# A change to a kernel

A Trainium2 kernel in Tile for eight cores. Each change is traced through the code before it is run; then its result is given, and at the end why.

## The inputs

From the reference program:

~~~python
D_MODEL = 1024
BATCH = 1
SEQ = 512
DEPTH = 2
N_A_LAYERS = DEPTH // 2
N_B_LAYERS = DEPTH - N_A_LAYERS
HEAD_DIM = 64
A_HEADS = D_MODEL // HEAD_DIM
A_WIDTH = A_HEADS * HEAD_DIM
B_WINDOWS = (128, 512, 2048)
B_DILATIONS = (1, 4, 16)
B_GROUPS = len(B_DILATIONS)
B_HEADS_PER_GROUP = D_MODEL // (2 * HEAD_DIM)
B_HEADS = B_GROUPS * B_HEADS_PER_GROUP
B_WIDTH = B_HEADS * HEAD_DIM
B_OUT_WIDTH = B_HEADS_PER_GROUP * HEAD_DIM
BLOCK = 128
NUM_BUCKETS = 32
MAX_DISTANCE = 2048
N_GROUPS = 4
EXPERTS_PER_GROUP = 4
N_EXPERTS = N_GROUPS * EXPERTS_PER_GROUP
TOP_K = 2
D_EXPERT = D_MODEL // 2
EPS = 1e-6
NEG = -1e30
SCALE = HEAD_DIM ** -0.5
kernel_name = "fox_dilated_yoco_hmoe"
_drawn_inputs = setup_float32
def setup_float32(seed: int = 0) -> dict:
    key = jax.random.key(0)
    ks = jax.random.split(key, 24)
    f32 = jnp.float32
    def nrm(k, shape, scale):
        return scale * jax.random.normal(k, shape, f32)
    def gain(k, shape):
        return 1.0 + 0.05 * jax.random.normal(k, shape, f32)
    res = (2 * DEPTH) ** -0.5
    return {
        "x": jax.random.normal(ks[0], (BATCH, SEQ, D_MODEL), f32),
        "a_norm": gain(ks[1], (N_A_LAYERS, D_MODEL)),
        "a_w_in": nrm(ks[2], (N_A_LAYERS, D_MODEL, 3 * A_WIDTH + A_HEADS), D_MODEL ** -0.5),
        "a_b_f": 2.0 + 0.5 * jax.random.normal(ks[3], (N_A_LAYERS, A_HEADS), f32),
        "a_q_gain": gain(ks[4], (N_A_LAYERS, HEAD_DIM)),
        "a_k_gain": gain(ks[5], (N_A_LAYERS, HEAD_DIM)),
        "a_w_out": nrm(ks[6], (N_A_LAYERS, A_WIDTH, D_MODEL), A_WIDTH ** -0.5 * res),
        "kv_norm": gain(ks[7], (D_MODEL,)),
        "kv_w": nrm(ks[8], (D_MODEL, 2 * B_WIDTH), D_MODEL ** -0.5),
        "kv_k_gain": gain(ks[9], (HEAD_DIM,)),
        "rel_bias": nrm(ks[10], (NUM_BUCKETS, B_HEADS), 0.5),
        "b_norm": gain(ks[11], (N_B_LAYERS, D_MODEL)),
        "b_w_q": nrm(ks[12], (N_B_LAYERS, D_MODEL, B_WIDTH), D_MODEL ** -0.5),
        "b_q_gain": gain(ks[13], (N_B_LAYERS, HEAD_DIM)),
        "b_w_out": nrm(ks[14], (N_B_LAYERS, B_OUT_WIDTH, D_MODEL), B_OUT_WIDTH ** -0.5 * res),
        "ffn_norm": gain(ks[15], (DEPTH, D_MODEL)),
        "moe_w_group": nrm(ks[16], (DEPTH, D_MODEL, N_GROUPS), D_MODEL ** -0.5),
        "moe_b_group": nrm(ks[17], (DEPTH, N_GROUPS), 0.01),
        "moe_w_expert": nrm(ks[18], (DEPTH, D_MODEL, N_EXPERTS), D_MODEL ** -0.5),
        "moe_b_expert": nrm(ks[19], (DEPTH, N_EXPERTS), 0.01),
        "moe_w_gate": nrm(ks[20], (DEPTH, N_EXPERTS, D_MODEL, D_EXPERT), D_MODEL ** -0.5),
        "moe_w_up": nrm(ks[21], (DEPTH, N_EXPERTS, D_MODEL, D_EXPERT), D_MODEL ** -0.5),
        "moe_w_down": nrm(ks[22], (DEPTH, N_EXPERTS, D_EXPERT, D_MODEL), D_EXPERT ** -0.5 * res),
    }
def setup_float32(seed=0):
    import zlib
    import numpy as np
    out = dict(_drawn_inputs(seed))
    spreads = {}
    factors = {'a_q_gain': 4.479,
     'a_k_gain': 3.84,
     'kv_norm': 6.537,
     'kv_k_gain': 8.0,
     'b_norm': 7.496,
     'b_q_gain': 8.0,
     'moe_b_group': 6.325,
     'moe_b_expert': 7.592}
    for name, (base, spread) in spreads.items():
        noise = np.random.default_rng([zlib.crc32(name.encode()), seed]).standard_normal(out[name].shape)
        drawn = base * np.exp(spread * noise) if base else spread * noise
        out[name] = __import__('jax').numpy.asarray(drawn.astype(out[name].dtype))
    for name, factor in factors.items():
        out[name] = (out[name] * factor).astype(out[name].dtype)
    return out
def setup_inputs():
    return {k: jnp.asarray(v).astype(jnp.bfloat16) for k, v in setup_float32(0).items()}
~~~

## The kernel

This version passes the check below. Parts that the changes do not touch are left out, as marked.

~~~python
import math
from contextlib import ExitStack
import numpy as np
import ml_dtypes
from concourse import mybir, bass
F32 = mybir.dt.float32
F16 = mybir.dt.float16
BF = mybir.dt.bfloat16
ACT = mybir.ActivationFunctionType
OP = mybir.AluOpType
AX = mybir.AxisListType
G8 = [list(range(8))]
S = 512
D = 1024
EPS = 1e-6
NEG = -1e30
CAP = 96
BROW = {"0q": (0, 384, 0, False), "0k": (384, 384, 0, True), "1q": (768, 256, 1, False),
        "1k": (1024, 256, 1, True), "2q": (1280, 256, 2, False), "2k": (1536, 256, 2, True)}
BL = 1792
PIECES = ((0, 128), (128, 256), (256, 384), (384, 512))
CHUNKS = [h * 4 + j for j in range(4) for h in range(2)]
def input_shard_spec():
    e8 = (None, ("core_a", "core_b", "hbm"), None, None)
    return {"moe_w_gate": e8, "moe_w_up": e8, "moe_w_down": e8}
def _bucket(dist):
    d = np.maximum(dist, 16).astype(np.float32)
    large = 16 + (np.log(d / np.float32(16)) / np.float32(math.log(2048 / 16)) * np.float32(16)).astype(np.int32)
    large = np.minimum(large, 31)
    return np.where(dist < 16, dist, large)
def _consts():
# ... lines 32 to 41 left out
    iota = np.tile(r[None, :].astype(np.float32), (128, 1))
    oh = np.zeros((33, BL), np.float32)
    def rows(o, n, g, delta):
        step = (1, 4, 4)[g]
        ok = (delta >= 0) & ((delta <= 128) if g < 2 else (delta % 4 == 0))
        bk = np.where(ok, _bucket(np.maximum(delta, 0) * step), 32)
        oh[bk, o + np.arange(n)] = 1.0
    for name, (o, n, g, up) in BROW.items():
        m = np.arange(n)
        rows(o, n, g, m - 127 if up else n - 129 - m if g == 0 else 127 - m)
    qr = np.tile(np.array([-64.0, -1.0, 0.0])[:, None], (1, 2 * S)).astype(np.float16)
    return dict(idb=idn.astype(bf), idh=idn.astype(np.float16), cb=cb, iota=iota.astype(np.float16), oh=oh.astype(bf),
                cf=np.concatenate([tri_in, pair, idn], axis=1), qr=qr)
def kernel(tc, ins, outs):
# ... lines 56 to 59 left out
    SYNC = mybir.DependencyInfo(mybir.DependencyClass.Sync, mybir.DependencyReason.DATA)
    NOSYNC = mybir.DependencyInfo(mybir.DependencyClass.NoSync, mybir.DependencyReason.DATA)
    def after(d, *ups):
        for u in ups:
            tc.add_manual_dep(d.ins, u.ins.name, SYNC, reason="pace")
        return d
    with ExitStack() as es:
        sb = es.enter_context(tc.sbuf_pool(name="sb", bufs=1))
        wk = es.enter_context(tc.sbuf_pool(name="wk", bufs=2))
        ps = es.enter_context(tc.psum_pool(name="ps", bufs=1))
        dr = es.enter_context(tc.tile_pool(name="dr", bufs=1, space=bass.MemoryType.DRAM))
        def mmt(shape, dt=F32, name="mm"):
            return ps.tile(shape, dt, tag="mm", bufs=5, name=name)
        def tpt(shape, dt, name="tp"):
            return ps.tile(shape, dt, tag="tp", bufs=2, name=name)
        def act_t(shape, dt=F32, name="ac"):
            return ps.tile(shape, dt, tag="ac", bufs=1, name=name)
        V, A, T, P_, SP = nc.vector, nc.scalar, nc.tensor, nc.gpsimd, nc.sync
        ET = mybir.EngineType
        inorder = {ET.PE, ET.Activation, ET.DVE}
        A.preload_act_table_set("natural_log_exp_and_others")
        xt = sb.tile([128, 4, D], BF, tag="p8", name="xt")
        nrm = sb.tile([28, 128], BF, name="nrm")
        idbt = sb.tile([128, 128], BF, name="idbt")
        identb = idbt[:]
        SP.dma_start(out=idbt[:], in_=cd["idb"][:, :])
        for t in range(4):
            (SP if t > 1 else A).dma_start(out=xt[:, t], in_=x_d[t * 128:(t + 1) * 128, :])
            if t == 0:
                A.dma_start(out=nrm[0:8, :], in_=ins["a_norm"][0].rearrange("(k p) -> k p", p=128))
        wa = sb.tile([128, 8, 386], BF, tag="w9", name="wa")
        win = ins["a_w_in"][0].rearrange("(k p) e -> p k e", p=128)
        cb = sb.tile([128, 640], BF, name="cb")
        cf = sb.tile([128, 384], F32, name="cf")
# ... lines 94 to 98 left out
        identt = sb.tile([128, 128], F16, name="identt")
        ident = identt[:]
        SP.dma_start(out=identt[:], in_=cd["idh"][:, :])
        def bcast(src, n, name):
            t = sb.tile([128, n], BF, name=name)
            P_.dma_start(out=t[:], in_=src.partition_broadcast(128))
            return t
        epsb = sb.tile([128, 1], F32, name="epsb")
        P_.memset(epsb[:], EPS)
        onesf = sb.tile([128, 128], F32, name="onesf")
        P_.memset(onesf[:], 1.0)
        bfb = bcast(ins["a_b_f"][0, bass.ds(pid * 2, 2)], 2, "bfb")
        ones64 = sb.tile([128, 64], F16, name="ones64")
        P_.memset(ones64[:], 1.0)
        cumx = sb.tile([128, 4, 2, 3], F16, name="cumx")
        P_.memset(cumx[:], 1.0)
        nmx = sb.tile([128, 4, 2, 3], F16, name="nmx")
# ... lines 116 to 123 left out
        qa = sb.tile([67, 2, S], F16, name="qa")
        ka = sb.tile([67, 2, S], F16, name="ka")
        SP.dma_start(out=qa[64:67].rearrange("p h s -> p (h s)"), in_=cd["qr"][:, :])
        iotat = sb.tile([128, 128], F16, name="iotat")
        iota = iotat[:]
        rel = sb.tile([33, 3], BF, name="rel")
        P_.memset(rel[32:33, :], NEG)
        P_.dma_start(out=rel[0:32, :].unsqueeze(2), in_=ins["rel_bias"].rearrange("b (g h) -> b g h", g=3)[:, :, bass.ds(pid, 1)])
        relb = sb.tile([33, 3, 128], BF, name="relb")
        P_.tensor_copy(relb[:], rel[:].unsqueeze(2).to_broadcast([33, 3, 128]))
        brow = sb.tile([128, BL], BF, tag="hA", name="brow")
        oh = sb.tile([33, BL], BF, tag="hB", name="oh")
        P_.dma_start(out=oh[:], in_=cd["oh"][:, :])
        xloc = sb.tile([128, 512], BF, name="xloc")
# ... lines 138 to 140 left out
        fng = [sb.tile([128, 512], BF, name=f"fng{l}") for l in range(2)]
        rbias = [sb.tile([64, 20], BF, name=f"rb{l}") for l in range(2)]
        wr = [sb.tile([128, 8, 20], BF, name=f"wr{l}") for l in range(2)]
        def load_route(l, *ups):
            for h in range(2):
                after(SP.dma_start(out=fng[l][h * 64:(h + 1) * 64, :], in_=ins["ffn_norm"][l, h * 512:(h + 1) * 512].partition_broadcast(64)), *ups)
            after(SP.dma_start(out=rbias[l][:, 0:4], in_=ins["moe_b_group"][l].partition_broadcast(64)), *ups)
            after(SP.dma_start(out=rbias[l][:, 4:20], in_=ins["moe_b_expert"][l].partition_broadcast(64)), *ups)
            after(SP.dma_start(out=wr[l][:, :, 0:4], in_=ins["moe_w_group"][l].rearrange("(k p) e -> p k e", p=128)), *ups)
            after(SP.dma_start(out=wr[l][:, :, 4:20], in_=ins["moe_w_expert"][l].rearrange("(k p) e -> p k e", p=128)), *ups)
        load_route(0)
        wao = sb.tile([128, 8, D], BF, tag="r16", name="wao")
        SP.dma_start(out=wao[:], in_=ins["a_w_out"][0].rearrange("(k p) e -> p k e", p=128))
        W = {}
        def load_w(l, nm, e, *ups, parts=1, which=None):
            src = ins["moe_w_" + nm]
            n = 4 if nm == "down" else 8
            if (l, nm, e) not in W:
                W[l, nm, e] = sb.tile([128, n, D if nm == "down" else 512], BF, tag=f"w_{nm}{e}", name=f"w_{nm}{l}{e}")
            m = n // parts
            for i in which or range(parts):
                after(SP.dma_start(out=W[l, nm, e][:, i * m:(i + 1) * m], in_=src[l, e].rearrange("(k p) f -> p k f", p=128)[:, i * m:(i + 1) * m]), *ups)
        load_w(0, "gate", 0)
        load_w(0, "up", 0)
        wkv = sb.tile([128, 8, 576], BF, tag="w9", name="wkv")
        bq_v = ins["b_w_q"][0].rearrange("(k p) e -> p k e", p=128)
        kv_v = ins["kv_w"][:].rearrange("(k p) e -> p k e", p=128)
        def load_kv(parts, *ups):
            for i in parts:
                g = i % 3
                o, src, off = ((g * 128, bq_v, 0), (g * 128 + 64, kv_v, 0), (384 + g * 64, kv_v, 1536))[i // 3]
                after(SP.dma_start(out=wkv[:, :, o:o + 64], in_=src[:, :, bass.ds(pid * 64 + g * 512 + off, 64)]), *ups)
        def lnexp_rsqrt(out, in_, scale, tmp):
            A.activation(tmp, in_, ACT.Ln, bias=epsb[0:in_.shape[0], :], scale=scale)
            A.activation(out, tmp, ACT.Exp, scale=-0.5)
        oT = sb.tile([128, 8, 64], F16, name="oT")
        ng = sb.tile([128, 28], F32, name="ng")
        xT = sb.tile([128, 8, S], F16, tag="x8", name="xT")
        ssx = sb.tile([128, 4], F32, name="ssx")
        rx = sb.tile([128, 4], F32, name="rx")
        ec = sb.tile([128, 4], F32, name="ec")
        dg = sb.tile([128, 4, 128], BF, name="dg")
        v = sb.tile([128, 4, 128], F16, name="v")
        lfp = sb.tile([128, 4, 2], F32, name="lfp")
        P_.memset(lfp[:], 0.0)
        gq = sb.tile([128, 2], F32, name="gq")
        def row_sq(pp, name):
            sq = wk.tile([128, S], BF, tag="sq", name=name + "sq")
            A.activation(sq[:], pp[:], ACT.Square)
            return sq
        def row_sum(sq, extra, name):
            ssp = tpt([128, S], F32, name + "ss")
            if extra is not None:
                T.matmul(ssp[:], onesb, extra, start=True, stop=False)
            T.matmul(ssp[:], blkb, sq[:], start=extra is None, stop=True)
            return ssp
        def row_rs(ssp, half, eps, name):
            cs = slice(half * 256, half * 256 + 256)
            rk = wk.tile([128, 256], F32, tag="rk", bufs=4, name=name + "rk")
            A.activation(rk[:], ssp[:, cs], ACT.Ln, bias=epsb[:] if eps else 0.0, scale=1.0 / 64)
            A.activation(rk[:], rk[:], ACT.Exp, scale=-0.5)
            return rk
        def rs_pair(ssp, name, between):
            rk = {}
            for half in (1, 0):
                cs = slice(half * 256, half * 256 + 256)
                rk[half] = wk.tile([128, 256], F32, tag="rk", bufs=4, name=name + "rk")
                A.activation(rk[half][:], ssp[:, cs], ACT.Ln, scale=1.0 / 64)
            between()
            for half in (1, 0):
                A.activation(rk[half][:], rk[half][:], ACT.Exp, scale=-0.5)
            return rk
        def halves():
            for half in range(2):
                yield half, slice(half * 256, half * 256 + 256)
        def dummy(n, rhs, lhs=None):
            pp = tpt([128, S], F32, "warm")
            ops = [T.matmul(pp[:], ident if lhs is None else lhs, rhs, start=True, stop=True) for i in range(n)]
            return ops[0]
        with tc.manual_schedule(engines=inorder):
            idle = sb.tile([128, 512], BF, tag="t_u", name="idle")
            V.memset(idle[:], 0.0)
            dummy(5, idle[:], idle[:, 0:128])
            ng_ps = act_t([128, 28], BF, "ng_ps")
            T.transpose(ng_ps[:, 0:8], nrm[0:8, :], identb[0:8, 0:8])
            V.tensor_copy(ng[:, 0:8], ng_ps[:, 0:8])
            xps = []
            for t in range(4):
                xps.append(mmt([128, 8, 128], BF, "xtp"))
                for k in range(8):
                    T.transpose(xps[t][:, k], xt[:, t, k * 128:(k + 1) * 128], identb)
            dummy(5, idle[:], idle[:, 0:128])
            def square_x(t):
                junk = wk.tile([128, D], BF, tag="junk", bufs=1, name="junk")
                A.activation(junk[:], xt[:, t], ACT.Square, accum_out=ssx[:, t:t + 1])
# ... lines 236 to 242 left out
            square_x(3)
            pk, pv, pq = (mmt([128, S], F32, n) for n in ("pk", "pv", "pq"))
            fp = act_t([128, 4, 2], F32, "fp")
            for k in range(8):
                T.matmul(pk[:], wa[:, k, 128:256], xT[:, k], start=(k == 0), stop=(k == 7))
# ... lines 248 to 254 left out
            zf = sb.tile([128, 4, 2], F32, name="zf")
# ... lines 256 to 258 left out
            za = sb.tile([128, 8], F32, name="za")
            V.scalar_tensor_tensor(za[:], zflat, -1.0, zflat, OP.mult, OP.min)
            ze = sb.tile([128, 8], F32, name="ze")
            A.activation(ze[:], za[:], ACT.Exp)
            A.activation(ze[:], ze[:], ACT.Ln, bias=1.0)
            lf = sb.tile([128, 4, 2], F32, name="lf")
# ... lines 265 to 270 left out
            ssk = row_sum(sqk, dgf, "k")
            ng_ps2 = tpt([128, 28], BF, "ng_ps2")
            T.transpose(ng_ps2[:], nrm[:], identb[0:28, 0:28])
            V.tensor_copy(ng[:, 8:28], ng_ps2[:, 8:28])
            V.scalar_tensor_tensor(gq[:, 0:1], ng[:, 24:25], 0.125, ng[:, 25:26], OP.mult, OP.mult)
            V.scalar_tensor_tensor(gq[:, 1:2], ng[:, 26:27], 0.125, ng[:, 27:28], OP.mult, OP.mult)
            for k in range(2, 8):
                T.matmul(pq[:], wa[:, k, 0:128], xT[:, k], start=False, stop=(k == 7))
            cp = act_t([128, 4, 2], F32, "cp")
            T.matmul(cp[:], tri_f, lf[:], start=True, stop=False)
            T.matmul(cp[:], onesf[:], lfp[:], start=False, stop=True)
            rk = rs_pair(ssk, "k", lambda: None)
            sqq = row_sq(pq, "q")
            def proj_v(ts):
                for t in ts:
                    for k in range(8):
                        T.matmul(pv[:, t * 128:(t + 1) * 128], xT[:, k, t * 128:(t + 1) * 128], wa[:, k, 256:384], start=(k == 0), stop=(k == 7))
# ... lines 288 to 295 left out
            rq = rs_pair(ssq, "q", lambda: None)
            kc = tpt([3, 2, S], F16, "kc")
            for h in range(2):
                for t in range(4):
                    T.transpose(kc[:, h, t * 128:(t + 1) * 128], cumx[:, t, h], ident)
            proj_v(range(1, 2))
            fillA = xT[:, 0]
# ... lines 303 to 307 left out
            qlo = wk.tile([128, 256], F32, tag="rk", bufs=4, name="qlo")
# ... lines 309 to 314 left out
            def s_sc(t):
                N = (t + 1) * 128
                ts = slice(t * 128, N)
                for h in range(2):
                    sc = scs[t, h] = mmt([128, N], F32, "sc")
                    T.matmul(sc[:], qa[0:66, h, ts], ka[0:66, h, 0:N], start=True, stop=False)
                    T.matmul(sc[:, ts], ident, maskb, start=False, stop=True)
            def s_max(t, h):
                V.tensor_reduce(nmx[:, t, h, 2:3], scs[t, h][:], AX.X, OP.max, negate=True)
            def s_row(t):
                nt = tpt([3, 2, 128], F16, "nt")
                for h in range(2):
                    T.transpose(nt[:, h], nmx[:, t, h], ident)
                V.tensor_copy(qa[64:67, :, t * 128:(t + 1) * 128], nt[:])
            def s_exp(t):
                ts = slice(t * 128, (t + 1) * 128)
                for h in range(2):
                    st = mmt([128, t + 1, 128], F32, "st")
                    for b in range(t + 1):
                        T.matmul(st[:, b], ka[:, h, b * 128:(b + 1) * 128], qa[:, h, ts], start=True, stop=(b < t))
                    T.matmul(st[:, t], ident, maskT, start=False, stop=True)
                    pT = wk.tile([128, 4, 128], F16, tag=f"pT{h}", name="pT")
                    A.activation(pT[:, 0:t + 1], st[:], ACT.Exp)
                    pTs[t, h] = pT
            def s_pv(t):
                po = (act_t if t % 2 else tpt)([128, 2, 128], F32, "po")
                for o in (1, 0):
                    for b in range(t + 1):
                        for h in range(2):
                            hp = slice(h * 64, (h + 1) * 64)
                            T.matmul(po[hp, o], ones64[:] if o else v[:, b, hp], pTs[t, h][:, b], start=(b == 0), stop=(b == t))
                rd = wk.tile([128, 128], F32, name="rd")
                A.activation(rd[:], po[:, 1], ACT.Ln)
                A.activation(rd[:], rd[:], ACT.Exp, scale=-1.0)
                return V.tensor_tensor(oT[:, 2 * t:2 * t + 2, :].rearrange("p a b -> p (a b)"), po[:, 0], rd[:], OP.mult)
# ... lines 350 to 382 left out
        def block(outs_, sems):
            return tc.collective(replica_groups=G8, shared_outs=outs_, sems=sems)
        def send(cc, i, out, in_, **kw):
            inc = cc.remote_dma_broadcast_einops(out, in_, remote_sem=cc.sems[i], **kw)
            cc.wait_inc(cc.sems[i], inc, acquire=[out])
        def route_tiles(l):
            xg = sb.tile([128, 8, 512], F16, tag="x8", name=f"xg{l}")
            Ga = sb.tile([128, 4, 20], F32, tag="t_Ga", name=f"Ga{l}")
            return xg, Ga
        bias = {}
        bscr = dr.tile([128, BL], BF, name="bscr")
        def bias_rows(*ups):
            after(SP.dma_start(out=bscr[:], in_=brow[:]), *ups)
        def bias_tables(*ups):
            bs = bscr[:]
            for nm, (o, n, g, up) in BROW.items():
                t = sb.tile([128, n - 128], BF, name="bias" + nm)
                after(SP.dma_start(out=t[:], in_=bass.AP(bs.tensor, bs.offset + o + 127, [[BL - 1, 128], [1, n - 128]])), *ups)
                bias[nm] = t
        def out_proj(lhs, w, terms):
            pps = [mmt([128, 256], F32, f"opj{i}") for i in range(2)]
            for half, cs in halves():
                for i, src in enumerate(terms):
# ... lines 406 to 414 left out
        def bias_sums():
            for g, (o, n) in enumerate(((0, 768), (768, 512), (1280, 512))):
                for i, c0 in enumerate(range(o, o + n, n // 2)):
                    pp = mmt([128, n // 2], F32, "bb")
                    T.matmul(pp[:], relb[:, g], oh[:, c0:c0 + n // 2], start=True, stop=True)
                    A.copy(brow[:, c0:c0 + n // 2], pp[:])
        def route(cc, l, pps, h, xg, Ga, fill):
            u = sb.tile([128, 512], F16, tag="t_u", name=f"u{l}")
            ss = wk.tile([128, 2], F32, name="ss")
            marks = {}
            tp = tpt([128, 4, 128], F16, "utp")
            uT = sb.tile([128, 4, 128], F16, tag="t_uT", name=f"uT{l}")
            for half, cs in halves():
                V.tensor_tensor(u[:, cs], pps[half][:], fng[l][:, cs], OP.mult)
                send(cc, half, xg[:, :, cs], u[:, cs], repeat="R (q p) c -> S (R p) q c", sizes={"q": 8})
                junk = wk.tile([128, D], BF, tag="junk", bufs=1, name="junk2")
                A.activation(junk[:, cs], pps[half][:], ACT.Square, accum_out=ss[:, half:half + 1])
                for k in (2 * half, 2 * half + 1):
                    T.transpose(tp[:, k], u[:, k * 128:(k + 1) * 128], ident)
                dummy(1 + half, fill)
            sp = act_t([128, 1], F32, "ssp")
            for half in range(2):
                T.matmul(sp[:], pair, ss[:, half:half + 1], start=(half == 0), stop=(half == 1))
            dummy(1, fill)
            marks["u"] = V.tensor_copy(uT[:], tp[:])
            rs = wk.tile([128, 1], F32, name="rs")
            lnexp_rsqrt(rs[:], sp[:], 1.0 / D, rs[:])
            lp = act_t([64, 20], F32, "lp")
            for k in range(8):
                T.matmul(lp[:], uT[:, k % 4, (k // 4) * 64:(k // 4 + 1) * 64], wr[l][:, k], start=(k == 0), stop=(k == 7))
            dummy(6 if l == 0 else 8, fill)
            if l == 0:
                bias_sums()
                dummy(1, fill)
            Gt = sb.tile([64, 20], F32, tag="t_Gt", name=f"Gt{l}")
            A.copy(Gt[:, 18:19], rs[0:64, :])
            A.copy(Gt[:, 19:20], rs[0:64, :])
            L = wk.tile([64, 20], F32, name="L")
            V.scalar_tensor_tensor(L[:], lp[:], rs[0:64, :], rbias[l][:], OP.mult, OP.add)
            ngm = wk.tile([64, 1], F32, name="ngm")
            V.tensor_reduce(ngm[:], L[:, 0:4], AX.X, OP.max, negate=True)
            Le = L[:, 4:20].rearrange("p (g e) -> p g e", g=4)
            gmx = wk.tile([64, 4], F32, name="gmx")
            V.tensor_reduce(gmx[:], Le, AX.X, OP.max)
            ee = wk.tile([64, 4, 4], F32, name="ee")
            V.tensor_tensor(ee[:], Le, gmx[:].unsqueeze(2).to_broadcast([64, 4, 4]), OP.subtract)
            A.activation(ee[:], ee[:], ACT.Exp)
            eg = wk.tile([64, 4], F32, name="eg")
            A.activation(eg[:], L[:, 0:4], ACT.Exp, bias=ngm[:], accum_out=Gt[:, 17:18])
            gm = wk.tile([64, 4], F32, name="gm")
            V.tensor_scalar(gm[:], L[:, 0:4], ngm[:], 0.0, OP.add, OP.is_lt)
            el = wk.tile([64, 4, 4], F32, name="el")
            V.scalar_tensor_tensor(el[:], gm[:].unsqueeze(2).to_broadcast([64, 4, 4]), NEG, L[:, 4:20].rearrange("p (g e) -> p g e", g=4), OP.mult, OP.add)
            m8 = wk.tile([64, 8], F32, name="m8")
# ... lines 469 to 472 left out
            for half, cs in halves():
                (V.tensor_copy if half else A.copy)(h[:, cs], pps[half][:])
            return marks
        h1 = sb.tile([128, 512], F32, name="h1")
        oR = sb.tile([128, 8, 64], F16, name="oR")
# ... lines 478 to 484 left out
        def moe(l, xg, Ga, marks, fill):
            mine = Ga[:, :, bass.ds(pid * 2, 2)]
            m = sb.tile([128, 4, 2], BF, tag="t_m", name=f"m{l}")
            marks["g"] = V.tensor_scalar(m[:], mine, 0.0, None, OP.is_gt)
            pos = act_t([128, 4, 2], F32, "pos")
            with tc.manual_schedule(engines={ET.PE}):
                for t in range(4):
                    for w in range(t + 1):
                        T.matmul(pos[:, t], trib if w == t else onesb, m[:, w], start=(w == 0), stop=(w == t))
                dummy(2, fill)
            pm = sb.tile([128, 4, 2], F32, tag="t_pm", name=f"pm{l}")
            V.tensor_scalar(pm[:], m[:], -1000.0, 1000.0, OP.mult, OP.add)
            V.tensor_tensor(pm[:], pm[:], pos[:], OP.add)
            def gather(pm, tag):
                P1 = sb.tile([128, 4, 2, CAP], F16, tag="t_P1", name=f"P1{l}")
                pps = [mmt([128, 2, 2 * CAP], F32, f"gat{i}") for i in range(4)]
                for t in range(4):
                    for e in range(2):
                        V.tensor_scalar(P1[:, t, e], iota[:, 0:CAP], pm[:, t, e:e + 1], Ga[:, t, 18:19], OP.is_equal, OP.mult)
                    for e0, e1 in ((0, 2),) if t else ((0, 1), (1, 2)):
                        for k in range(8):
                            hf, k4 = divmod(k, 4)
                            T.matmul(pps[k // 2][:, k % 2, e0 * CAP:e1 * CAP], xg[:, hf * 4 + t, k4 * 128:(k4 + 1) * 128], P1[:, t, e0:e1].rearrange("p e c -> p (e c)"), start=(t == 0 and e0 == 0 and k % 2 == 0), stop=(t == 3 and k % 2 == 1))
                xs = sb.tile([128, 8, 2 * CAP], F16, tag=tag, name=f"xs{l}")
                for i in range(4):
                    (V.tensor_copy if i % 2 else A.copy)(xs[:, 2 * i:2 * i + 2], pps[i][:])
                return xs
            g32 = sb.tile([128, 4, 2], F32, tag="t_g32", name=f"g32{l}")
            def experts(pm, xs):
                gi = sb.tile([128, 4], F32, tag="t_gi", name=f"gi{l}")
# ... lines 515 to 517 left out
                P = sb.tile([128, 4, 2, CAP], F16, tag="t_P", name=f"P{l}")
# ... lines 519 to 522 left out
                PT = sb.tile([CAP, 2, S], F16, tag="t_PT", name=f"PT{l}")
                for e in range(2):
                    cs = slice(e * CAP, (e + 1) * CAP)
                    pg, pu = mmt([128, 4, CAP], F32, "pg"), mmt([128, 4, CAP], F32, "pu")
                    for w, pp in ((W[l, "gate", e], pg), (W[l, "up", e], pu)):
                        for j in range(4):
                            for k in range(8):
                                marks["ffn"] = T.matmul(pp[:, j], w[:, k, j * 128:(j + 1) * 128], xs[:, k, cs], start=(k == 0), stop=(k == 7))
                    sg = wk.tile([128, 4, CAP], F32, tag="sg", name="sg")
                    marks["silu"] = A.activation(sg[:], pg[:], ACT.Silu)
                    hid = wk.tile([128, 4, CAP], BF, tag="hid", bufs=3, name="hid")
                    V.tensor_tensor(hid[:], sg[:], pu[:], OP.mult)
                    hids.append(hid)
                    tp = tpt([CAP, S], F16, "pttp")
                    for t in range(4):
                        T.transpose(tp[:, t * 128:(t + 1) * 128], P[:, t, e], ident)
                    (A.copy if e else V.tensor_copy)(PT[:, e], tp[:])
                return hids, PT
            def finisher(hids, PT, part, put):
                y = sb.tile([CAP, 2, 2, 512], BF, tag="t_y", name=f"y{l}")
                def down(pc, e):
                    c0, c1 = PIECES[pc]
                    pp = mmt([CAP, 2, c1 - c0], F32, "yp")
                    for j in range(4):
                        T.matmul(pp[:], hids[e][:, j], W[l, "down", e][:, j].rearrange("p (h c) -> p h c", h=2)[:, :, c0:c1], start=(j == 0), stop=(j == 3))
                    if e:
                        V.tensor_copy(y[:, e, :, c0:c1], pp[:])
                    else:
                        A.copy(y[:, e, :, c0:c1], pp[:])
                def combine(pc):
                    c0, c1 = PIECES[pc]
                    n = 512 // (c1 - c0)
                    for hf in range(2):
                        for tt in range(0, 4, n):
                            pp = mmt([128, n, c1 - c0], F32, "cmb")
                            for t in range(tt, tt + n):
                                for e in range(2):
                                    T.matmul(pp[:, t - tt], PT[:, e, t * 128:(t + 1) * 128], y[:, e, hf, c0:c1], start=(e == 0), stop=(e == 1))
                            put(tt + hf if n == 4 else tt, part[:, hf * 4 + tt:hf * 4 + tt + n, c0:c1], pp[:])
                return down, combine
            with tc.manual_schedule(engines={ET.PE}):
                xs = gather(pm, "t_xs")
            parts = experts(pm, xs)
            tc.add_manual_dep(A.preload_act_table_set("natural_log_exp_and_others").ins, marks["silu"].ins.name, NOSYNC, reason="order")
            part = sb.tile([128, 8, 512], BF, tag="p8", name=f"part{l}")
            rc = sb.tile([128, 8, 512], BF, tag="r8", name=f"rc{l}")
            rx_ = dr.tile([128, 8, 512], BF, name=f"rx{l}")
            ma = sb.tile([128, 4, 16], BF, tag="t_ma", name=f"ma{l}")
            V.tensor_scalar(ma[:], Ga[:, :, 0:16], 0.0, None, OP.is_gt)
            cnt = act_t([1, 16], F32, "cnt")
            for t in range(4):
                T.matmul(cnt[:], onesb[:, 0:1], ma[:, t], start=(t == 0), stop=(t == 3))
            nxi = sb.tile([1, 1], mybir.dt.int32, tag="t_nx", name=f"nx{l}")
            over = wk.tile([1, 16], F32, name="over")
            V.tensor_scalar(over[:], cnt[:], float(CAP), None, OP.subtract)
            V.tensor_reduce(nxi[:], over[:], AX.X, OP.max)
            def spread(cc, then=lambda: None):
                def put(tt, o, p):
                    marks["part"] = (V.tensor_copy if tt else A.copy)(o, p)
                down, combine = finisher(*parts, part, put)
                def leave(pc):
                    c0, c1 = PIECES[pc]
                    combine(pc)
                    send(cc, pc, rc[:, :, c0:c1], part[:, :, c0:c1], rearrange="R (S p) q c -> S (q p) R c")
# ... lines 587 to 599 left out
            def overflow(cc, again):
                nx = nc.values_load(nxi[0:1, 0:1], engines=[ET.PE, ET.Activation, ET.DVE, ET.SP, ET.Pool], min_val=-CAP, max_val=S - CAP,
                                    skip_runtime_bounds_check_because="a count of at most 512 tokens")
                with tc.If(nx > 0):
                    acc = sb.tile([128, 8, 512], BF, tag="p8", name=f"acc{l}")
                    gx = sb.tile([128, 4, 2], F32, tag="t_m2", name=f"gx{l}")
                    V.tensor_scalar(gx[:], pm[:], float(CAP), None, OP.is_ge)
                    V.tensor_tensor(gx[:], gx[:], g32[:], OP.mult)
                    with tc.For_i(0, 4) as t:
                        sc = sb.tile([128, 4], F32, tag="t_sc", name=f"sc{l}")
                        V.tensor_copy(sc[:, 0:2].unsqueeze(1), gx[:, bass.ds(t, 1), :])
                        V.tensor_copy(sc[:, 2:3].unsqueeze(1), Ga[:, bass.ds(t, 1), 18:19])
                        xq = sb.tile([128, 2, 512], F16, tag="t_xs", name=f"xq{l}")
# ... lines 613 to 615 left out
                        xqT = sb.tile([128, 8, 128], F16, tag="t_PT", name=f"xqT{l}")
                        xp = tpt([128, 8, 128], F16, "xqtp")
                        for k in range(8):
                            T.transpose(xp[:, k], xq[:, k // 4, (k % 4) * 128:(k % 4 + 1) * 128], ident)
                        V.tensor_copy(xqT[:], xp[:])
                        res = sb.tile([128, 2, 512], F32, tag="t_y", name=f"res{l}")
                        for e in range(2):
                            pg, pu = mmt([128, 512], F32, "pgx"), mmt([128, 512], F32, "pux")
                            for w, pp in ((W[l, "gate", e], pg), (W[l, "up", e], pu)):
                                for k in range(8):
                                    T.matmul(pp[:], xqT[:, k], w[:, k], start=(k == 0), stop=(k == 7))
                            sg = wk.tile([128, 512], F32, tag="sg", name="sgx")
                            marks["silu"] = A.activation(sg[:], pg[:], ACT.Silu)
                            hid = wk.tile([128, 512], BF, tag="hid", bufs=3, name="hidx")
                            V.tensor_tensor(hid[:], sg[:], pu[:], OP.mult)
                            hp = tpt([128, 4, 128], BF, "hidtp")
                            for j in range(4):
                                T.transpose(hp[:, j], hid[:, j * 128:(j + 1) * 128], identb)
                            hT = wk.tile([128, 4, 128], BF, tag="hid", bufs=3, name="hidT")
                            V.tensor_copy(hT[:], hp[:])
                            for hf in range(2):
                                pp = mmt([128, 512], F32, "ypx")
                                for j in range(4):
                                    T.matmul(pp[:], hT[:, j], W[l, "down", e][:, j, hf * 512:(hf + 1) * 512], start=(j == 0), stop=(j == 3))
                                if e == 0:
                                    V.tensor_scalar(res[:, hf], pp[:], sc[:, 0:1], None, OP.mult)
                                else:
                                    V.scalar_tensor_tensor(res[:, hf], pp[:], sc[:, 1:2], res[:, hf], OP.mult, OP.add)
                        for hf in range(2):
                            V.tensor_copy(acc[:, bass.ds(t + hf * 4, 1), :], res[:, hf:hf + 1])
                    send(cc, 4, rx_[:], acc[:], rearrange="R (S p) q c -> S (q p) R c")
                    el = sb.tile([128, 8, 512], BF, tag="p8", name=f"el{l}")
                    SP.dma_start(out=el[:], in_=rx_[:])
                    more = wk.tile([128, 512], F32, tag="sg", name="more")
                    V.tensor_tensor(more[:], el[:, 0], el[:, 1], OP.add)
                    for r in range(2, 8):
                        V.tensor_tensor(more[:], more[:], el[:, r], OP.add)
                    last = again(more)
                    if l == 0:
                        tc.add_manual_dep(A.preload_act_table_set("natural_log_exp_and_others").ins, last.ins.name, NOSYNC, reason="order")
            return rc, rx_, spread, overflow
        def total(rc, pc, h, hout):
            cs = slice(*PIECES[pc])
            pp = mmt([128, cs.stop - cs.start], F32, "rsm")
            for r in range(8):
                T.matmul(pp[:], identb, rc[:, r, cs], start=(r == 0), stop=(r == 7))
            return V.tensor_tensor(hout[:, cs], h[:, cs], pp[:], OP.add)
        wbo = sb.tile([64, 8, D], BF, tag="r16", name="wbo")
        load_w(0, "gate", 1, marks0["u"], parts=4, which=(2, 3))
        load_w(0, "up", 1, marks0["gt"])
        for e in range(2):
            load_w(0, "down", e, marks0["gt"])
        load_kv(range(4, 9), marks0["gt"])
        bias_rows(marks0["gt"])
        load_route(1, marks0["gt"])
        bias_tables()
        rc0, rx0, spread0, overflow0 = moe(0, xg0, Ga0, marks0, v[:].rearrange("p t c -> p (t c)"))
        hparts = [sb.tile([128, 512], BF, name=f"hpart{i}") for i in range(2)]
        def split_h1(eng, *ups):
            after(eng.tensor_copy(hparts[0][:], h1[:]), *ups)
            eng.tensor_tensor(hparts[1][:], h1[:], hparts[0][:], OP.subtract)
        split_h1(P_, marks0["g"])
        wkf = wkv[:].bitcast(F16)
        for i in range(9):
            o = ((i % 3) * 128, (i % 3) * 128 + 64, 384 + (i % 3) * 64)[i // 3]
            c = 8 if i // 3 else 16
            after(P_.tensor_tensor(wkf[:, :, o:o + 64], wkv[:, :, o:o + 64], ng[:, c:c + 8].unsqueeze(2).to_broadcast([128, 8, 64]), OP.mult), marks0["g"])
        qc = sb.tile([65, 3, S], F16, name="qc")
        kc2 = sb.tile([65, 3, S], F16, name="kc2")
        P_.memset(kc2[64:65], 1.0)
        v0 = sb.tile([128, 4, 128], F16, name="v0")
        v12 = sb.tile([128, 4, 2, 128], F16, name="v12")
        fill1 = v0[:].rearrange("p t c -> p (t c)")
        P_.memset(v0[:], 1.0)
        P_.memset(v12[:], 1.0)
        mT = sb.tile([64, 8, 64], F16, name="mT")
        nm0 = sb.tile([128, 4], F16, name="nm0")
        nm12 = sb.tile([128, 2, 4], F16, name="nm12")
        hsT = sb.tile([128, 4, 2, 64], F16, name="hsT")
        ssr = sb.tile([2, 64], BF, name="ssr")
        ssh = sb.tile([2, 64], BF, name="ssh")
        ssa = sb.tile([2, S], BF, name="ssa")
        low = sb.tile([2, 1], F32, name="low")
        P_.memset(low[:], -1.0)
        P_.memset(low[0:1], 0.0)
        xall = sb.tile([128, 8, 512], F16, tag="xb", name="xall")
        xall2 = dr.tile([128, 8, 512], F16, name="xall2")
        sqT = sb.tile([128, 8, 64], BF, name="sqT")
        def squares(k0, k1):
            A.activation(sqT[:, k0:k1], hsT[:].rearrange("p k h f -> p (k h) f")[:, k0:k1], ACT.Square)
        cmark = {}
        def perm(ap):
            return ap.rearrange("p (j r) -> p r j", r=4)
        pqks = {}
        def projC(g, ks):
            if g not in pqks:
                pqks[g] = mmt([128, S], F32, "pqk")
            for i in ks:
                k = CHUNKS[i]
                rhs = xall[:, i] if g == 0 else perm(xall[:, i])
                cmark[g] = T.matmul(pqks[g][:], wkf[:, k, g * 128:(g + 1) * 128], rhs, start=(i == 0), stop=(i == 7))
        with block([rc0[:], xall[:], ssa[:], rx0[:], xall2[:]], 11) as cc:
            hTs = []
            spread0(cc)
            for pc, (c0, c1) in enumerate(PIECES):
                js = slice(c0 // 128, c1 // 128)
                n = (c1 - c0) // 128
                hTs.append((tpt, tpt, act_t, mmt)[pc]([128, n, 128], F32, "hT"))
                for j in range(n):
                    for i, hp in enumerate(hparts):
                        T.matmul(hTs[pc][:, j], hp[:, c0 + j * 128:c0 + (j + 1) * 128], identb, start=(j == 0 and i == 0), stop=False)
                for j in range(n):
                    for r in range(8):
                        T.matmul(hTs[pc][:, j], rc0[:, r, c0 + j * 128:c0 + (j + 1) * 128], identb, start=False, stop=(r == 7 and j == n - 1))
                marks0["hs"] = (V.tensor_copy if pc else A.copy)(hsT[:, js], hTs[pc][:].rearrange("p k (h f) -> p k h f", h=2))
                send(cc, 5 + pc, xall[:, c0 // 64:c1 // 64], hsT[:, js].rearrange("p k h f -> p (k h) f"), repeat="R p k f -> S p k (R f)")
                squares(c0 // 64, c1 // 64)
            def again(more):
                V.tensor_tensor(h1[:], h1[:], more[:], OP.add)
                split_h1(V)
                tp = tpt([128, 4, 128], F32, "moreT")
                for k in range(4):
                    T.transpose(tp[:, k], more[:, k * 128:(k + 1) * 128], idf)
                V.tensor_tensor(hsT[:], hsT[:], tp[:].rearrange("p k (h f) -> p k h f", h=2), OP.add)
                squares(0, 8)
                send(cc, 10, xall2[:], hsT[:].rearrange("p k h f -> p (k h) f"), repeat="R p k f -> S p k (R f)")
                SP.dma_start(out=xall[:], in_=xall2[:])
                return marks0["silu"]
            pqks[0] = mmt([128, S], F32, "pqk")
            overflow0(cc, again)
            with tc.manual_schedule(engines=inorder):
                projC(0, range(2))
                sp = act_t([2, 64], F32, "sspr")
                for j in range(8):
                    T.matmul(sp[:], onesb[:, 0:2], sqT[:, j], start=(j == 0), stop=(j == 7))
                V.tensor_copy(ssh[:], sp[:])
                V.scalar_tensor_tensor(ssr[:], ssh[:], low[:], sp[:], OP.mult, OP.add)
                send(cc, 9, ssa[:], ssr[:], repeat="R p f -> S p (R f)")
                projC(0, range(2, 8))
        with tc.manual_schedule(engines=inorder):
            ecr = sb.tile([1, S], BF, name="ecr")
            V.tensor_scalar(ecr[:], ssa[0:1], 64 * EPS / D, 64 * EPS * EPS, OP.mult, OP.add)
            rsv = sb.tile([128, 8], F32, name="rsv")
            def rows_v():
                sv = act_t([128, 8], F32, "sv")
                for t in range(4):
                    T.matmul(sv[:, t:t + 1], ssa[:, t * 128:(t + 1) * 128], onesb[0:2, 0:1], start=True, stop=True)
                for r in range(4):
                    T.matmul(sv[:, 4 + r:5 + r], perm(ssa[:])[:, r], onesb[0:2, 0:1], start=True, stop=True)
                lnexp_rsqrt(rsv[:], sv[:], 1.0 / D, rsv[:])
            def sumC(sq, g):
                ssp = tpt([128, S], F32, "css")
                T.matmul(ssp[:], onesb[0:1, :], ecr[:] if g == 0 else perm(ecr[:]), start=True, stop=False)
                T.matmul(ssp[:], blkb, sq[:], start=False, stop=True)
                return ssp
            def normC(g, ssp):
                pp = pqks[g]
                rk = {half: row_rs(ssp, half, False, "c") for half in range(2)}
                for half, cs in halves():
                    V.scalar_tensor_tensor(qc[0:64, g, cs], pp[0:64, cs], gq[0:64, 1:2], rk[half][0:64, :], OP.mult, OP.mult)
                    V.tensor_tensor(kc2[0:64, g, cs], pp[64:128, cs], rk[half][64:128, :], OP.mult)
            def s12(g):
                sc = mmt([128, 4, 128], F32, "sc12")
                for r in range(4):
                    rs_ = slice(r * 128, (r + 1) * 128)
                    T.matmul(sc[:, r], qc[0:64, g, rs_], kc2[0:64, g, rs_], start=(r == 0), stop=False)
                T.matmul(sc[:], ident, bias[f"{g}q"][:].unsqueeze(1).to_broadcast([128, 4, 128]), start=False, stop=True)
                V.tensor_reduce(nm12[:, g - 1, :], sc[:], AX.X, OP.max, negate=True)
            def s0(ts):
                sc = mmt([128, 2, 256], F32, "sc0")
                for t in ts:
                    o = 0 if t else 128
                    T.matmul(sc[:, t % 2, o:256], qc[0:64, 0, t * 128:(t + 1) * 128], kc2[0:64, 0, max(t - 1, 0) * 128:(t + 1) * 128], start=(t % 2 == 0), stop=False)
                    T.matmul(sc[:, t % 2, o:256], ident, bias["0q"][:, o:256], start=False, stop=(t % 2 == 1))
                return sc
            def max0(ts, sc):
                if ts[0] == 0:
                    V.tensor_reduce(nm0[:, 0:1], sc[:, 0, 128:256], AX.X, OP.max, negate=True)
                    V.tensor_reduce(nm0[:, 1:2], sc[:, 1], AX.X, OP.max, negate=True)
                else:
                    V.tensor_reduce(nm0[:, 2:4], sc[:], AX.X, OP.max, negate=True)
            def proj_v0(ts):
                for t in ts:
                    for k in range(8):
                        T.matmul(pv0[:, t], xall[:, k, t * 128:(t + 1) * 128], wkf[:, CHUNKS[k], 384:448], start=(k == 0), stop=(k == 7))
            def evac_v12(rs_):
                for r in rs_:
                    A.activation(v12[:, r, :, 0:64], pv12[r // 2][:, r % 2].rearrange("p (g c) -> p g c", g=2), ACT.Copy, scale=rsv[:, 4 + r:5 + r])
            def proj_v12(rs_):
                for r in rs_:
                    for k in range(8):
                        T.matmul(pv12[r // 2][:, r % 2], perm(xall[:, k])[:, r], wkf[:, CHUNKS[k], 448:576], start=(k == 0), stop=(k == 7))
            sq = row_sq(pqks[0], "c0")
            projC(1, range(8))
            sq1 = row_sq(pqks[1], "c1")
            normC(0, sumC(sq, 0))
            projC(2, range(4))
            normC(1, sumC(sq1, 1))
            projC(2, range(4, 8))
            sq = row_sq(pqks[2], "c2")
            max0((0, 1), s0((0, 1)))
            ssp = sumC(sq, 2)
            pv12 = [mmt([128, 2, 128], F32, "pv12")]
            proj_v12((0,))
            sc23 = s0((2, 3))
# ... lines 821 to 823 left out
            proj_v12((1,))
            pv12.append(mmt([128, 2, 128], F32, "pv12"))
            rows_v()
            evac_v12(range(2))
            s12(2)
            nr0 = tpt([1, S], F16, "nr0")
            for t in range(4):
                T.transpose(nr0[:, t * 128:(t + 1) * 128], nm0[:, t:t + 1], ident)
            r0 = sb.tile([1, S], F16, name="r0")
            A.copy(r0[:], nr0[:])
            V.tensor_tensor(nm12[:, 0], nm12[:, 0], nm12[:, 1], OP.min)
            proj_v12(range(2, 4))
            evac_v12(range(2, 4))
            nr = tpt([1, S], F16, "nr")
            for r in range(4):
                T.transpose(nr[:, r * 128:(r + 1) * 128], nm12[:, 0, r:r + 1], ident)
            pv0 = mmt([128, 4, 64], F32, "pv0")
            proj_v0(range(4))
            V.tensor_tensor(qc[64:65, 1, :].rearrange("o (r j) -> o r j", r=4), nr[:].rearrange("o (r j) -> o r j", r=4), perm(r0[:]), OP.min)
            A.copy(qc[64:65, 2, :], qc[64:65, 1, :])
            V.tensor_copy(perm(qc[64:65, 0, :]), qc[64:65, 1, :].rearrange("o (r j) -> o r j", r=4))
            V.tensor_tensor(v0[:, :, 0:64], pv0[:], rsv[:, 0:4].unsqueeze(2).to_broadcast([128, 4, 64]), OP.mult)
            po = mmt([128, S], F32, "poc")
            ex = {}
            def exp12(g):
                st = mmt([128, 4, 128], F32, "st12")
                for r in range(4):
                    rs_ = slice(r * 128, (r + 1) * 128)
                    T.matmul(st[:, r], kc2[:, g, rs_], qc[:, g, rs_], start=(r == 0), stop=False)
                T.matmul(st[:], ident, bias[f"{g}k"][:].unsqueeze(1).to_broadcast([128, 4, 128]), start=False, stop=True)
                ex[g] = wk.tile([128, 4, 128], F16, tag="ex12", name="ex12")
                A.activation(ex[g][:], st[:], ACT.Exp)
            def exp0(b0):
                st = mmt([128, 2, 256], F32, "st0")
                for b in (b0, b0 + 1):
                    n = 256 if b < 3 else 128
                    T.matmul(st[:, b - b0, 0:n], kc2[:, 0, b * 128:(b + 1) * 128], qc[:, 0, b * 128:b * 128 + n], start=(b == b0), stop=False)
                    T.matmul(st[:, b - b0, 0:n], ident, bias["0k"][:, 0:n], start=False, stop=(b > b0))
                e = wk.tile([128, 512], F16, tag="ex0", name="ex0")
                n = 384 if b0 else 512
                A.activation(e[:, 0:n], st[:].rearrange("p b c -> p (b c)")[:, 0:n], ACT.Exp)
                ex[0, b0] = e
            def pv_12(g):
                for r in range(4):
                    T.matmul(perm(po[:])[:, r], v12[:, r, g - 1], ex[g][:, r], start=(g == 1 and r == 0), stop=False)
            def pv_0(b0):
                for b in (b0, b0 + 1):
                    n = 256 if b < 3 else 128
                    T.matmul(po[:, b * 128:b * 128 + n], v0[:, b], ex[0, b0][:, (b % 2) * 256:(b % 2) * 256 + n], start=False, stop=(b == 3))
            exp12(1)
# ... lines 874 to 880 left out
            rd = sb.tile([64, S], F32, name="rdc")
# ... lines 882 to 888 left out
        after(SP.dma_start(out=wbo[:], in_=ins["b_w_out"][0].rearrange("(k p) e -> p k e", p=64)), cmark[0])
        load_w(1, "gate", 1, cmark[0])
        load_w(1, "up", 1, cmark[0])
        mR = sb.tile([64, 8, 64], F16, name="mR")
        h3 = sb.tile([128, 512], F32, name="h3")
# ... lines 894 to 896 left out
        with block([xg1[:], Ga1[:]], 3) as cc:
            with tc.manual_schedule(engines={ET.PE}):
                _, pps = out_proj(mR, wbo, [rc0[:, r] for r in range(8)] + hparts)
                marks1 = route(cc, 1, pps, h3, xg1, Ga1, fill1)
        for e in range(2):
            load_w(1, "down", e, marks1["gt"])
        rc1, rx1, spread1, overflow1 = moe(1, xg1, Ga1, marks1, fill1)
        h4 = sb.tile([128, 512], BF, name="h4")
        fin = sb.tile([128, 8, 512], BF, name="fin")
        fin2 = dr.tile([128, 8, 512], BF, name="fin2")
        with block([rc1[:], fin[:], rx1[:], fin2[:]], 10) as cc:
            spread1(cc)
            def settle1(i, dst):
                for pc in range(len(PIECES)):
                    cs = slice(*PIECES[pc])
                    last = total(rc1, pc, h3, h4)
                    if dst is fin:
                        send(cc, i + pc, dst[:, :, cs], h4[:, cs], repeat="R p c -> S p R c")
                if dst is not fin:
                    send(cc, i, dst[:], h4[:], repeat="R p c -> S p R c")
                return last
            def again1(more):
                V.tensor_tensor(h3[:], h3[:], more[:], OP.add)
                last = settle1(9, fin2)
                SP.dma_start(out=fin[:], in_=fin2[:])
                return last
            settle1(5, fin)
            overflow1(cc, again1)
        for c0, c1 in ((0, 256), (256, 512)):
            for hf in range(2):
                (SP if hf else A).dma_start(out=outs[0][0].rearrange("(r p) c -> p r c", r=8)[:, :, hf * 512 + c0:hf * 512 + c1], in_=fin[hf * 64:(hf + 1) * 64, :, c0:c1])
~~~

## The check

Each version is built for the chip and then run in the instruction-level simulator with its race detector on. The run must end, and the outputs must be finite and agree with the reference within bounds. A version can fail by a data race, a semaphore race, a deadlock, NaN or inf, wrong values, a read of memory that it has not written, or a refusal by the build. The simulator fills memory that was never written with NaN and refuses most reads of bytes that still belong to an earlier tile. Tile gives a tile its slot at its first write; tiles of one tag take their slots in the order in which the code first writes them, while other ready work may be reordered; a deadlock over slots is found when the kernel is built.

## Change 1, to the kernel above

~~~diff
--- before.py
+++ after.py
@@ -708,8 +708,8 @@
             return ap.rearrange("p (j r) -> p r j", r=4)
         pqks = {}
         def projC(g, ks):
-            if g not in pqks:
-                pqks[g] = mmt([128, S], F32, "pqk")
+            if 0 in ks:
+                pqks[g] = (mmt if g else act_t)([128, S], F32, "pqk")
             for i in ks:
                 k = CHUNKS[i]
                 rhs = xall[:, i] if g == 0 else perm(xall[:, i])
@@ -741,17 +741,16 @@
                 send(cc, 10, xall2[:], hsT[:].rearrange("p k h f -> p (k h) f"), repeat="R p k f -> S p k (R f)")
                 SP.dma_start(out=xall[:], in_=xall2[:])
                 return marks0["silu"]
-            pqks[0] = mmt([128, S], F32, "pqk")
             overflow0(cc, again)
             with tc.manual_schedule(engines=inorder):
-                projC(0, range(2))
-                sp = act_t([2, 64], F32, "sspr")
+                projC(0, range(4))
+                sp = tpt([2, 64], F32, "sspr")
                 for j in range(8):
                     T.matmul(sp[:], onesb[:, 0:2], sqT[:, j], start=(j == 0), stop=(j == 7))
                 V.tensor_copy(ssh[:], sp[:])
                 V.scalar_tensor_tensor(ssr[:], ssh[:], low[:], sp[:], OP.mult, OP.add)
                 send(cc, 9, ssa[:], ssr[:], repeat="R p f -> S p (R f)")
-                projC(0, range(2, 8))
+                projC(0, range(4, 8))
         with tc.manual_schedule(engines=inorder):
             ecr = sb.tile([1, S], BF, name="ecr")
             V.tensor_scalar(ecr[:], ssa[0:1], 64 * EPS / D, 64 * EPS * EPS, OP.mult, OP.add)
~~~

### Trace

1. The diff in order.
 - `projC`: the allocation test becomes `if 0 in ks`. Group 0 takes tag "ac" (bufs=1); groups 1 and 2 keep "mm" (bufs=5). All are [128, 512] F32.
 - `pqks[0] = mmt(...)` before `overflow0` is removed.
 - The first call grows from `range(2)` to `range(4)`, so `xall[:, 2]` and `xall[:, 3]` are read earlier.
 - `sp` [2, 64] F32 moves from "ac" to "tp" (bufs=2).
 - The second call shrinks to `range(4, 8)`.

2. Does the new test allocate exactly once per group? Printed calls are `projC(0, range(4))`, `projC(0, range(4, 8))`, `projC(1, range(8))`, `projC(2, range(4))` and `projC(2, range(4, 8))`. The test is true, false, true, true, false. Each second half therefore finds its existing tile, and the old dictionary test is not missed.

3. Accumulation for g=0: i=0 has `start=(i == 0)`, i=1 to 3 accumulate, then eight `sp` matmuls run, then i=4 to 7, with stop at 7. All eight chunks are covered once. The `sp` group opens with its own start between the halves. Could that start clear the open sum? The Trainium skill's PSUM page limits the clear to the 2 KiB bank written. `sp` is in a tp bank and the sum is in the ac bank; tiles are padded to a bank each, so the bits of the open group survive.

4. Space: 128 partitions by 512 F32 is 2048 bytes, one bank. The tag counts stay 5+2+1 = 8 banks. The ac tag already held `hTs[2]`, [128, 1, 128] F32, in one padded bank, so the new maximum does not add a bank.

5. The single ac slot: the printed first writes in order are `cnt`, `hTs[2]`, `pqks[0]`, `sv`, and later the tiles of `route`. `cnt` is released after `V.tensor_scalar(over[:], cnt[:], ...)`, `hTs[2]` after `V.tensor_copy` into `hsT`. Neither waits for anything projC produces, so i=0 gets the slot.

6. Release of `pqks[0]`: its readers are `row_sq(pqks[0], "c0")` on ScalarE and the four VectorE operations of `normC(0, sumC(sq, 0))`. `sv` is first written in `rows_v()`, well after. PE order is projC(0), projC(1), sumC 0, projC(2) first half, sumC 1, the rest, and only then `sv`. Could in-order PE block on `sv` while `normC(0)` needs later PE work? `normC(0)` needs only `css` of group 0, whose `ecr` comes from `ssa`, sent before this block. All that PE work precedes `sv`, so the wait ends. Lines 821 to 823 lie before `rows_v` and are left out, as are parts of `overflow` and `spread`; nothing is assumed of them.

7. The tp slots: `hTs[0]` and `hTs[1]` occupy both, and leave after their copies into `hsT`. `sp` depends on `sqT`, made by `squares` from `hsT`, so those copies come first anyway. Inside the If, `xqtp`, `hidtp` and `moreT` are consumed by VectorE before the branch ends. Next come `sp`, `css` 0, `css` 1, `css` 2, `nr0`. `css` 1 needs `sp` freed: its last reader is the `ssr` operation, which needs only `ssh`, `low` and `sp`. `css` 2 needs `css` 0 freed by `row_rs`, ahead of it. No cycle appears.

8. Earlier reads of `xall`: sends 5 and 6 write `xall[:, 0:2]` and `xall[:, 2:4]`, each with `acquire=[out]`. PE now needs send 6 before the `sp` matmuls and so before send 9. Might cores wait on each other? Send 6 on every core depends on `hsT[:, 1]` only, from `hparts` and `rc0`, never on `ssa` or send 9. All peers reach it without `ssa` or send 9. If overflow runs, `SP.dma_start(out=xall[:], in_=xall2[:])` precedes projC in code and is tracked on the same tile.

9. The removed line only named a tile; its slot came at its first write, which was already after the If. No wait disappears with it.

10. Legality and bank sharing: `sp` is still the one PSUM input of `V.scalar_tensor_tensor(ssr[:], ssh[:], low[:], sp[:], ...)`. On `pqks[0]`, ScalarE's Square precedes VectorE's normC through `sq`, `css` and `rk`, so those two reads of one bank are ordered.

11. Weighing: no printed line leads to a failure. The riskiest new access is the ac bank passing from `pqks[0]` to `sv`; it closes because every printed reader in `normC(0, sumC(sq, 0))` needs only PE work ahead of `rows_v()`. The forecast is a pass, with the remaining doubt in unseen lines.

Verdict before the run: it passes the check (chance of passing: 90 in 100).

### Result

The version passed the check.

## Why change 1 passed

A near version deadlocked:

~~~text
concourse.bass_interp.DeadlockException: Deadlock detected!
Tile pgx_1328 (needed by I-1292, BassTileConditionalBlock from kernel.py::603) is waiting for a slot of tag 'mm' of pool 'ps' (bufs=5); only 1 of that tag's slots is held (by pqk_1283), but this control-flow block can't start until as many are free as its body uses.
If the tiles on a line above must be live at the same time, raise bufs= for their tag or give some of them another tag.
Core 0, ins I-1440, InstMatmult from kernel.py::716 deadlocked waiting for instruction I-1436, InstDMACopy from kernel.py::742 to complete in instruction I-1440
[cut]
~~~

From that version to this one:

~~~diff
--- before.py
+++ after.py
@@ -709,6 +709,6 @@
         pqks = {}
         def projC(g, ks):
-            if g not in pqks:
-                pqks[g] = mmt([128, S], F32, "pqk")
+            if 0 in ks:
+                pqks[g] = (mmt if g else act_t)([128, S], F32, "pqk")
             for i in ks:
                 k = CHUNKS[i]
@@ -742,10 +742,8 @@
                 SP.dma_start(out=xall[:], in_=xall2[:])
                 return marks0["silu"]
-            pqks[0] = mmt([128, S], F32, "pqk")
-            T.matmul(pqks[0][:], ident, fill1, start=True, stop=True)
             overflow0(cc, again)
             with tc.manual_schedule(engines=inorder):
-                projC(0, range(2))
-                sp = act_t([2, 64], F32, "sspr")
+                projC(0, range(4))
+                sp = tpt([2, 64], F32, "sspr")
                 for j in range(8):
                     T.matmul(sp[:], onesb[:, 0:2], sqT[:, j], start=(j == 0), stop=(j == 7))
@@ -753,5 +751,5 @@
                 V.scalar_tensor_tensor(ssr[:], ssh[:], low[:], sp[:], OP.mult, OP.add)
                 send(cc, 9, ssa[:], ssr[:], repeat="R p f -> S p (R f)")
-                projC(0, range(2, 8))
+                projC(0, range(4, 8))
         with tc.manual_schedule(engines=inorder):
             ecr = sb.tile([1, S], BF, name="ecr")
~~~

The easiest place to break was the slot that `pqks[0]` holds around `overflow0(cc, again)`. Tile gives a slot at first write. Here that write is the i=0 matmul of `projC(0, range(4))`, which the code places after `overflow0`, and `(mmt if g else act_t)` puts the tile in tag "ac". So the sum holds no "mm" slot when the conditional block asks for its own.

The near version wrote the tile early: `T.matmul(pqks[0][:], ident, fill1, start=True, stop=True)` stands before `overflow0(cc, again)`. The message says the block needing `pgx` cannot start until as many "mm" slots are free as its body uses, while `pqk` holds one. The `pqk` tile is released only after the projC matmuls and its readers. The stuck projC matmul waits for the DMA of `SP.dma_start(out=xall[:], in_=xall2[:])` inside that block, so the wait closes on itself. The rule comes from the message.

In the passing kernel `pqks[0] = mmt(...)` also stood before `overflow0`, but no write followed until after it, and that protected it.

The remaining "ac" reuse also holds: `sv` is first written in `rows_v()`, after the PE work that `row_sq(pqks[0], "c0")` and `normC(0, sumC(sq, 0))` need, and `sp` has moved to "tp".

On a chip. No chip run of this version is shown, and a pass in the simulator leaves that open.

The trace in hindsight. The forecast was right. Step 9 decided it: the removed line "only named a tile; its slot came at its first write", which was after the If. That is the point the near version broke, though the trace did not say that a held "mm" slot would stop the conditional block. Steps 5 and 6 close the "ac" reuse.

The reason in step 6 holds: `ecr` "comes from `ssa`, sent before this block". `ssr` is computed from `sp`, and send 9 stands between the two projC(0) calls, ahead of the scheduled block that holds `normC(0, sumC(sq, 0))`. Send 9 therefore follows the first four chunks, and all of this precedes `sv`.

Steps 6 and 11 left unseen lines open; the pass settles them in the simulator.

To carry over. When a PSUM tile spans a Tile conditional block, check whether its first write comes before the block: a slot already held there can keep the block from starting if the tile's release needs work that waits for the block.
